# A change to a kernel

A Trainium2 kernel in Tile. Each change is traced through the code before it is run; then its result is given, and at the end why.

## The inputs

From the reference program:

~~~python
D_MODEL = 1024
BATCH = 1
SEQ = 1024
DEPTH = 2
RG_WIDTH = D_MODEL // 2
RG_BLOCKS = 8
RG_BLOCK = RG_WIDTH // RG_BLOCKS
CONV_WIDTH = 4
RG_C = 8.0
GLA_HEADS = 4
GLA_VDIM = D_MODEL // 2
GLA_KDIM = GLA_VDIM // 2
GLA_HK = GLA_KDIM // GLA_HEADS
GLA_HV = GLA_VDIM // GLA_HEADS
GLA_LOWRANK = 16
GLA_GATE_TAU = 16.0
GLA_CHUNK = 64
EVEN_IN = 2 * RG_WIDTH + 2 * GLA_KDIM + 2 * GLA_VDIM + GLA_LOWRANK
MIX_WIDTH = RG_WIDTH + GLA_VDIM
FOX_HEADS = 16
FOX_HD = D_MODEL // FOX_HEADS
FOX_BLOCK = 128
ODD_IN = 4 * D_MODEL + FOX_HEADS
D_FF = 4 * D_MODEL
N_EVEN = (DEPTH + 1) // 2
N_ODD = DEPTH // 2
ALPHA = (2 * DEPTH) ** 0.25
BETA = (8 * DEPTH) ** -0.25
LN_EPS = 1e-5
RMS_EPS = 1e-6
DEPTH_2 = 1
D_MIX = D_MODEL
D_A = D_MIX // 2
D_B = D_MIX - D_A
HEADS_A = 4
HEAD_DIM_A = D_A // HEADS_A
HEADS_B = 8
CHUNK = 128
CONV_B_WIDTH = 31
D_FF_2 = 2816
CONV_F_WIDTH = 3
D_IN = 2 * D_A + 2 * D_B
DEEPNORM_ALPHA = (2.0 * DEPTH_2) ** 0.25
_first_inputs = second_inputs
def setup_inputs(seed=0):
    out = dict(first_inputs(seed))
    for name, value in second_inputs(seed + 1).items():
        if name != "x":
            out[name + "_2"] = value
    return out
def setup_inputs(seed=0):
    import zlib
    import numpy as np
    out = dict(_drawn_inputs(seed))
    spreads = {}
    factors = {'ev_conv_b': 2.803,
     'ev_rg_ba': 44.453,
     'ev_rg_bx': 31.743,
     'ev_gla_w_up': 2.748,
     'ev_gla_b_up': 8.0,
     'ev_gla_norm_g': 6.141,
     'od_b_f': 32.28,
     'od_q_norm_g': 8.0,
     'od_k_norm_g': 8.0,
     'mlp_b1': 3.722,
     'mlp_b2': 2.675,
     'ln1_g_2': 2.69}
    for name, (base, spread) in spreads.items():
        noise = np.random.default_rng([zlib.crc32(name.encode()), seed]).standard_normal(out[name].shape)
        drawn = base * np.exp(spread * noise) if base else spread * noise
        out[name] = __import__('jax').numpy.asarray(drawn.astype(out[name].dtype))
    for name, factor in factors.items():
        out[name] = (out[name] * factor).astype(out[name].dtype)
    return out
~~~

## The kernel

This version passes the check below. Parts that the changes do not touch are left out, as marked.

~~~python
from contextlib import ExitStack
import numpy as np
import concourse.bass as bass
import concourse.tile as tile
from concourse import mybir
from concourse._compat import with_exitstack
F32 = mybir.dt.float32
F32R = mybir.dt.float32r
I32 = mybir.dt.int32
AF = mybir.ActivationFunctionType
ALU = mybir.AluOpType
AX = mybir.AxisListType
ALPHA = 4.0 ** 0.25
ALPHA2 = 2.0 ** 0.25
LN_EPS = 1e-5
RMS_EPS = 1e-6
RSQ = float(0x5F3759DF - (1 << 22) - 2 ** 31)
def _unit_index():
    idx = {}
    def add(name, n):
        for i in range(n):
            idx[name, i] = len(idx)
# ... lines 23 to 38 left out
_UNITS = _unit_index()
_COLS = [
# ... lines 41 to 46 left out
_COFF = {}
_NC = 0
# ... lines 49 to 51 left out
_ROWS = ["lng0", "lng1", "lng2", "lng3", "lnb0", "lnb1", "lnb2", "lnb3", "b2_0", "b2_1",
         "adag0", "adag1", "adag2", "adag3", "bout", "ln1g", "ln1b", "ln2g", "ln2b",
         "glag", "lnag", "lnab", "binv", "bsp"]
_ROFF = {n: i for i, n in enumerate(_ROWS)}
# ... lines 56 to 58 left out
    def fm(w):
        n = w.shape[1] // 128
        return w.reshape(8, 128, n, 128).transpose(2, 1, 0, 3).reshape(n, 128, 1024)
    def tm(w):
        n = w.shape[1] // 256
        return w.reshape(2, 4, 128, n, 256).transpose(3, 0, 2, 1, 4).reshape(2 * n, 128, 1024)
    def rw(w):
        return w.reshape(-1, 128, 1024)
    def cl(v):
        return v.reshape(-1, 128).T
# ... lines 69 to 106 left out
    def r5(v):
        return np.concatenate([v.reshape(-1), z512])
# ... lines 109 to 120 left out
_ORDER = ["x", "wts", "ada", "adag", "cols", "rows", "sfm", "rgw", "wup", "wsp"]
class _Weights:
    def __init__(self, k, plan):
        self.k, self.plan = k, plan
        self.nd = self.ns = self.ng = 0
        self.look = 3
        self.stage, self.done = {}, {}
    def load(self, upto, force=False):
        k = self.k
        while self.nd < min(upto, len(self.plan), self.ns + self.look):
            u = self.plan[self.nd]
            if "src" in u and not force:
                return
            if u.get("direct"):
                self.nd += 1
                continue
            t = k.s4.tile([128, 1024], F32, tag="st", name="st")
            src = k.w_ap[_UNITS[u["key"]]] if "key" in u else u["src"]()
            k.nc.sync.dma_start(out=t, in_=src)
            self.stage[self.nd] = t
            self.nd += 1
    def split(self, upto, soft=False, lo=None):
        k, nc = self.k, self.k.nc
        while self.ns < min(upto, len(self.plan)):
            i = self.ns
            u = self.plan[i]
            if soft and ("dst" in u or "src" in u or u.get("direct") or u.get("gate", lambda: 1)() is None):
                return
            self.load(i + 1, True)
            self.load(i + 3)
            if u.get("direct"):
                self.ns += 1
                continue
            st = self.stage.pop(i)
            if "dst" in u:
                d = u["dst"]()
            else:
                d = k.w8.tile([128, 2, 1024], F32R, tag="w8", name="wu")
            if u.get("gate"):
                nc.gpsimd.tensor_tensor(out=st, in0=st, in1=u["gate"](), op=ALU.mult)
            nc.scalar.copy(d[:, 0, :], st)
            eng = lo or nc.vector
            eng.tensor_tensor(out=d[:, 1, :], in0=st, in1=d[:, 0, :].bitcast(F32), op=ALU.subtract)
            self.done[i] = d
            self.ns += 1
            self.load(i + 4)
    def get(self, key=None, n=1, ahead=1):
        i = self.ng
        if key is not None:
            assert self.plan[i].get("key") == key, (self.plan[i], key)
        self.ng += n
        self.split(i + n)
        self.split(i + n + ahead, True)
        r = [self.done.pop(j) for j in range(i, i + n)]
        return r[0] if n == 1 else r
# ... lines 176 to 178 left out
def tile_net(ctx: ExitStack, tc: tile.TileContext, x, wts, ada, adag, cols, rows, sfm, rgw, wup, wsp, out,
# ... lines 180 to 183 left out
    PS = bass.MemoryType.PSUM
    cst = ctx.enter_context(tc.tile_pool(name="cst", bufs=1))
    sm = ctx.enter_context(tc.tile_pool(name="sm", bufs=4))
    b32 = ctx.enter_context(tc.tile_pool(name="b32", bufs=3))
    k.w8 = w8 = ctx.enter_context(tc.tile_pool(name="w8", bufs=9))
    k.s4 = s4 = ctx.enter_context(tc.tile_pool(name="s4", bufs=3))
    t4 = ctx.enter_context(tc.tile_pool(name="t4", bufs=5))
    psp = ctx.enter_context(tc.tile_pool(name="psp", bufs=3, space=PS))
    pbp = ctx.enter_context(tc.tile_pool(name="pbp", bufs=2, space=PS))
    drm = ctx.enter_context(tc.tile_pool(name="drm", bufs=1, space=bass.MemoryType.DRAM))
    act, dve, pool, pe = nc.scalar, nc.vector, nc.gpsimd, nc.tensor
    def T4(name="t"):
        return t4.tile([128, 1024], F32, tag="t4", name=name)
    def W8(name="w", shape=(128, 2, 1024), dt=F32R):
        return w8.tile(list(shape), dt, tag="w8", name=name)
    def B32(name, shape, dt):
        return b32.tile(list(shape), dt, tag="b32", name=name)
    def PSUM(name="ps"):
        return psp.tile([128, 1024], F32, tag="ps", name=name)
    def PB(name="pb"):
        return pbp.tile([128, 512], F32, tag="pb", name=name)
    def tt(o, a, b, op, eng=None):
        (eng or dve).tensor_tensor(out=o, in0=a, in1=b, op=op)
    def stt(o, a, s, b, op0, op1, eng=None):
        (eng or dve).scalar_tensor_tensor(out=o, in0=a, scalar=s, in1=b, op0=op0, op1=op1)
    def ts(o, a, s1, s2, op0, op1=None, eng=None):
        if op1 is None:
            (eng or dve).tensor_scalar(out=o, in0=a, scalar1=s1, scalar2=None, op0=op0)
        else:
            (eng or dve).tensor_scalar(out=o, in0=a, scalar1=s1, scalar2=s2, op0=op0, op1=op1)
    MUL, ADD, SUB = ALU.mult, ALU.add, ALU.subtract
    d_gate = drm.tile([4, 1024], F32, name="d_gate")
    d_z = [drm.tile([1024, 1024], F32, name=f"d_z{i}") for i in range(2)]
    d_mix = [drm.tile([8, 128, 1024], F32, name=f"d_mix{i}") for i in range(3)]
    d_f = drm.tile([16, 4, 1024], F32, name="d_f")
    col = cst.tile([128, _NC], F32, name="col")
    ident = cst.tile([128, 128], F32, name="ident")
    ones = cst.tile([128, 128], F32, name="ones")
    mod = cst.tile([128, 4, 2, 8], F32, name="mod")
    gb = cst.tile([128, 5, 2, 8], F32, name="gb")
    sc = cst.tile([128, 8], F32, name="sc")
    lsl = cst.tile([128, 4], F32, name="lsl")
    epsc = cst.tile([128, 2], F32, name="epsc")
    idmask = cst.tile([128, 2, 128], F32R, name="idmask")
    mrow = cst.tile([128, 2, 8, 4], F32, name="mrow")
    def C(name, i=0, n=1):
        o = _COFF[name] + i
        return col[:, o:o + n]
    def row_bc(dst, name, n=1024):
        r = _ROFF[name]
        pool.dma_start(out=dst, in_=rows[r:r + 1, 0:n].to_broadcast([128, n]))
    def smt(n, name, dt=F32):
        if n > 8:
            return sm.tile([128, 16], dt, tag="smb", bufs=6, name=name)[:, 0:n]
        return sm.tile([128, 8], dt, tag="sms", bufs=16, name=name)[:, 0:n]
    def rsqrt(v, n, scale, eps, name):
        vh, sh, y, t = smt(n, name + "v"), smt(n, name + "s", I32), smt(n, name + "y"), smt(n, name + "t")
        ts(vh, v, 0.5 * scale, 0.5 * eps, MUL, ADD)
# ... lines 242 to 251 left out
    gate_row = {}
    mixw = {}
    st = _K()
    plan = []
    def W(name, *ii):
        for i in ii:
            plan.append({"key": (name, i)})
    def part(layer, units, name, p, gate, direct=()):
        def dst(what, j):
            def f():
                kk = (layer, p, what)
                if kk not in mixw:
                    mixw[kk] = B32(f"p{what}", (128, 4, 2, 1024), F32R)
                return mixw[kk][:, j]
            return f
        for j, u in enumerate(units):
            d = {"key": (name, u)}
            if p == 0:
                d["dst"] = dst("w", j)
            if gate is not None:
                d["gate"] = lambda: gate_row.get(gate)
            plan.append(d)
        for j, u in enumerate(units):
            d = {"src": (lambda u=u: d_mix[layer][u])}
            if p == 0:
                d["dst"] = dst("m", j)
            if u in direct:
                d = {"direct": True}
            plan.append(d)
    def mlp_plan(l):
        W(f"w1_{l}", 0, 1, 2, 3)
        for c in range(14):
            for j in (0, 1):
                plan.append({"key": (f"w2_{l}", 2 * c + j), "gate": lambda: gate_row.get(2 * l + 1)})
            W(f"w1_{l}", 2 * c + 4, 2 * c + 5) if c < 14 else None
        for j in range(28, 32):
            plan.append({"key": (f"w2_{l}", j), "gate": lambda: gate_row.get(2 * l + 1)})
    W("e_fm", 0, 2, 1, 3)
    W("e_tm", 0, 1, 4, 5)
    W("e_fm", 4, 5, 8)
    W("e_tm", 2, 3)
    W("e_fm", 9)
    W("e_tm", 6, 7)
    W("e_fm", 6, 7, 10, 11)
# ... lines 296 to 321 left out
    ws = _Weights(k, plan)
    bgq = []
    def bg(n=1):
        for _ in range(n):
            if bgq:
                try:
                    next(bgq[0])
                except StopIteration:
                    bgq.pop(0)
    def bg_all():
        while bgq:
            bg()
    def split(dst, src, eng_hi=None, eng_lo=None):
        (eng_hi or act.copy)(dst[:, 0, :], src)
        tt(dst[:, 1, :], src, dst[:, 0, :].bitcast(F32), SUB, eng_lo)
    def fm_mms(ps, w, uT, h):
        o = ps[:, h * 512:(h + 1) * 512]
        for kt in range(8):
            hi, lo = w[:, 0, kt * 128:(kt + 1) * 128], w[:, 1, kt * 128:(kt + 1) * 128]
            pe.matmul(out=o, lhsT=hi, rhs=uT[h][:, 0, kt, :], start=(kt == 0), stop=False)
            pe.matmul(out=o, lhsT=hi, rhs=uT[h][:, 1, kt, :], start=False, stop=False)
            pe.matmul(out=o, lhsT=lo, rhs=uT[h][:, 0, kt, :], start=False, stop=(kt == 7))
            yield
    def run(g):
        for _ in g:
            pass
    pend = []
    def flush():
        while pend:
            pend.pop(0)()
    def fm_unit(key, uT, evac, ahead=1):
        w = ws.get(key, ahead=ahead)
        ps = PSUM()
        run(fm_mms(ps, w, uT, 0))
        flush()
        run(fm_mms(ps, w, uT, 1))
        pend.append(lambda: evac(ps))
    def fm_unit_gen(key, uT, evac, ahead=1):
        w = ws.get(key, ahead=ahead)
        ps = PSUM()
        yield from fm_mms(ps, w, uT, 0)
        yield from fm_mms(ps, w, uT, 1)
        evac(ps)
    def tm_group(key, uT, evac, gen=False):
        wa, wb = ws.get(key, n=2, ahead=1)
        for q in range(2):
# ... lines 368 to 384 left out
            else:
                pend.append(lambda ps=ps, q=q: evac(ps, 4 * q))
    def tile_mms(hs, wsx, t, half=None):
        ps = PSUM()
        n = len(hs)
        for dh in range(2):
            o = ps[:, dh * 512:(dh + 1) * 512]
            for j in range(n):
                hh, hl = hs[j][:, 0, t * 128:(t + 1) * 128], hs[j][:, 1, t * 128:(t + 1) * 128]
                wh, wl = wsx[j][:, 0, dh * 512:(dh + 1) * 512], wsx[j][:, 1, dh * 512:(dh + 1) * 512]
                pe.matmul(out=o, lhsT=hh, rhs=wh, start=(j == 0), stop=False)
                pe.matmul(out=o, lhsT=hh, rhs=wl, start=False, stop=False)
                pe.matmul(out=o, lhsT=hl, rhs=wh, start=False, stop=(j == n - 1))
        return ps
    def add_res(xres, ps, t):
        tt(xres[:, t, :], xres[:, t, :], ps, ADD)
    def ln_fin(s6):
        mv = smt(2, "mv")
        dve.bn_aggr(out=mv, in_=s6)
        y = rsqrt(mv[:, 1:2], 1, 1.0, LN_EPS, "ln")
        nb = smt(1, "nb")
        ts(nb, mv[:, 0:1], y, -1.0, MUL, MUL)
        return y, nb
    def new_uT():
        return [None, None]
    def alloc_u(uT, h):
        uT[h] = B32(f"u{h}", (128, 2, 8, 512), F32R)
    def u_tile(xz, h, kt, uT, G, B, lo=None):
        pb = PB()
        for j in range(4):
            pe.transpose(pb[:, j * 128:(j + 1) * 128], xz[:, 4 * h + j, kt * 128:(kt + 1) * 128], ident)
        uf = T4("uf")[:, 0:512]
        act.activation(out=uf, in_=pb, func=AF.Identity, scale=G[:, kt:kt + 1], bias=B[:, kt:kt + 1])
        act.copy(uT[h][:, 0, kt, :], uf)
        tt(uT[h][:, 1, kt, :], uf, uT[h][:, 0, kt, :].bitcast(F32), SUB, lo)
    def boundary(hs, wsx, xres, G, B, keys, evacs, spill=None):
        uT = new_uT()
        todo = list(range(8))
        n = len(hs)
        for t in range(8):
            ps = PSUM()
            s6 = smt(12, "s6").rearrange("p (a b) -> p a b", b=6)
            if t == 5:
                alloc_u(uT, 0)
            for dh in range(2):
                if t >= 5:
                    for _ in range({(5, 0): 2, (6, 0): 2}.get((t, dh), 1)):
                        u_tile(xres, 0, todo.pop(0), uT, G, B)
                f = slice(dh * 512, (dh + 1) * 512)
                o = ps[:, f]
                for j in range(n):
                    hh, hl = hs[j][:, 0, t * 128:(t + 1) * 128], hs[j][:, 1, t * 128:(t + 1) * 128]
                    pe.matmul(out=o, lhsT=hh, rhs=wsx[j][:, 0, f], start=(j == 0), stop=False)
                    pe.matmul(out=o, lhsT=hh, rhs=wsx[j][:, 1, f], start=False, stop=False)
                    pe.matmul(out=o, lhsT=hl, rhs=wsx[j][:, 0, f], start=False, stop=(j == n - 1))
                if t == 0 and dh == 0:
                    flush()
                xr = xres[:, t, f]
                tt(xr, xr, o, ADD)
                dve.bn_stats(out=s6[:, dh, :], in_=xr)
            y, nb = ln_fin(s6)
            act.activation(out=xres[:, t, :], in_=xres[:, t, :], func=AF.Identity, scale=y, bias=nb)
            if spill is not None:
                pool.dma_start(out=spill[t * 128:(t + 1) * 128, :], in_=xres[:, t, :])
            if t == 3:
                ws.split(ws.ng + 1)
        pss = [PSUM() for _ in range(3)]
        w = [ws.get(keys[0], ahead=0)]
        ws.split(ws.ng + 2, lo=pool)
        run(fm_mms(pss[0], w[0], uT, 0))
        alloc_u(uT, 1)
        todo = list(range(8))
        for i in (1, 2):
            w.append(ws.get(keys[i], ahead=0))
            for c, _ in enumerate(fm_mms(pss[i], w[i], uT, 0)):
                if c % 2 == 0:
                    u_tile(xres, 1, todo.pop(0), uT, G, B)
        run(fm_mms(pss[0], w[0], uT, 1))
        ws.split(ws.ng + 1, True)
        run(fm_mms(pss[1], w[1], uT, 1))
        evacs[0](pss[0])
        run(fm_mms(pss[2], w[2], uT, 1))
        evacs[1](pss[1])
        pend.append(lambda: evacs[2](pss[2]))
        return uT
    def load_gate(s):
        g = T4("gate")
        pool.dma_start(out=g, in_=d_gate[s:s + 1, :].to_broadcast([128, 1024]))
        gate_row[s] = g
# ... lines 474 to 487 left out
    def xprime(xres, alpha, gname, bname, extra):
        gr, cr = xrows(alpha, gname, bname, extra)
        yield
        for t in range(8):
            xr = xres[:, t, :]
            stt(xr, xr, alpha, gr, MUL, MUL)
            tt(xr, xr, cr, ADD)
            yield
    sides = []
    def tick(n=1):
        for s in list(sides):
            s[1] -= n
            while s[1] <= 0:
                try:
                    s[1] += next(s[0]) or 1
                except StopIteration:
                    sides.remove(s)
                    break
    def drive(main):
        for n in main:
            tick(n or 1)
    def drain(*gens):
        while any(not gens or s[0] in gens for s in sides):
            tick()
    def side(g):
        sides.append([g, 0])
        return g
    def fm_g(key, uT, evac, ahead=1, mid=None):
        w = ws.get(key, ahead=ahead)
        ps = PSUM()
        for i, _ in enumerate(fm_mms(ps, w, uT, 0)):
            if i == 3:
                flush()
            yield 1
        if mid:
            mid()
        for _ in fm_mms(ps, w, uT, 1):
            yield 1
        pend.append(lambda: evac(ps))
    def tm_g(key, uT, evac, ahead=1):
        wa, wb = ws.get(key, n=2, ahead=ahead)
        for q in range(2):
            ps = PSUM()
            for j in range(4):
                t = 4 * q + j
# ... lines 533 to 545 left out
            pend.append(lambda ps=ps, q=q: evac(ps, 4 * q))
    def ada_sums(acc, s, g):
        pb = PB() if s == 0 else PSUM()
        for j in range(4):
            pe.matmul(out=pb[:, j:j + 1], lhsT=acc[:, j * 128:(j + 1) * 128], rhs=ones[:, 0:1], start=True, stop=True)
        for w in range(2):
            o = _COFF["adab"] + 16 * s + 8 * w + 2 * g
            stt(mod[:, s, w, 2 * g:2 * g + 2], pb[:, 2 * w:2 * w + 2], float(w), col[:, o:o + 2], ADD, ADD)
    def ada_acc(acc, w, kt):
        if kt == 0:
            ts(acc, w, sc[:, 0:1], None, MUL)
        else:
            stt(acc, w, sc[:, kt:kt + 1], acc, MUL, ADD)
    def ada_side(jobs, step):
        def load(s, g, q):
            t = s4.tile([128, 1024], F32, tag="st", name="sta")
            nc.sync.dma_start(out=t, in_=ada[s, g, q] if g < 4 else adag[s, q])
            return t
        todo = [(s, g, q) for s, g in jobs for q in range(8 if g == 4 else 4)]
        nxt = load(*todo[0])
        yield step
        for i, (s, g, q) in enumerate(todo):
            t = nxt
            if q == 0:
                acc = T4("acc")
            if g == 4:
                ada_acc(acc, t, q)
            else:
                for j in range(2):
                    ada_acc(acc[:, 0:512], t[:, j * 512:(j + 1) * 512], 2 * q + j)
            if i + 1 < len(todo):
                nxt = load(*todo[i + 1])
            yield step
            if g < 4 and q == 3:
                ada_sums(acc[:, 0:512], s, g)
            if g == 3 and q == 3:
                fold(s - 1, s, "lng", 8 * (s - 1), "lnb", 8 * (s - 1))
            if g == 4 and q == 7:
                ps = PSUM()
                for j in range(2):
                    pe.matmul(out=ps[0:1, j * 512:(j + 1) * 512], lhsT=ones[:, 0:1], rhs=acc[:, j * 512:(j + 1) * 512],
                              start=True, stop=True)
                r = acc[0:1, :]
                rr = T4("gr")[0:1, :]
                pool.dma_start(out=rr, in_=rows[_ROFF[f"adag{s}"]:_ROFF[f"adag{s}"] + 1, :])
                stt(r, ps[0:1, :], 1.0, rr, ADD, ADD)
                pool.dma_start(out=d_gate[s:s + 1, :], in_=r)
    def fold(i, s, gname, go, bname, bo):
        tt(gb[:, i, 0, :], C(gname, go, 8), mod[:, s, 1, :], MUL)
        tt(gb[:, i, 1, :], C(bname, bo, 8), mod[:, s, 1, :], MUL)
        tt(gb[:, i, 1, :], gb[:, i, 1, :], mod[:, s, 0, :], ADD)
    def start(keys, evacs):
        nc.sync.dma_start(out=col, in_=cols)
        xin = B32("xin", (128, 8, 1024), F32)
        x3 = x.rearrange("(t p) f -> p t f", p=128)
        def load(g):
            f = slice(g * 256, (g + 1) * 256)
            nc.sync.dma_start(out=xin[:, :, f], in_=x3[:, :, f])
            r = []
            for i in range(2):
                t = W8("ada", (128, 2, 1024), F32)
                nc.sync.dma_start(out=t, in_=ada[0, g, 2 * i:2 * i + 2].rearrange("q p n -> p q n"))
                r.append(t)
            return r
        stage = [load(0)]
        pool.memset(ident, 0.0)
        pool.affine_select(out=ident, in_=ident, compare_op=ALU.not_equal, fill=1.0, base=0, pattern=[[-1, 128]],
                           channel_multiplier=1)
        dve.memset(ones, 1.0)
        dve.memset(epsc[:, 0:1], RMS_EPS)
        dve.memset(epsc[:, 1:2], LN_EPS)
        act.activation(out=sc, in_=C("c", 0, 8), func=AF.Sigmoid)
        tt(sc, sc, C("c", 0, 8), MUL)
        uT = new_uT()
        alloc_u(uT, 0)
        alloc_u(uT, 1)
        pss = [PSUM() for _ in range(3)]
        gens = []
        for g in range(4):
            if g < 3:
                ws.load(g + 1)
                stage.append(load(g + 1))
            acc = T4("acc")[:, 0:512]
            for kt in range(8):
                ada_acc(acc, stage[g][kt // 4][:, kt // 2 % 2, (kt % 2) * 512:(kt % 2) * 512 + 512], kt)
            ada_sums(acc, 0, g)
            if g < 3:
                w = ws.get(keys[g], ahead=0)
                gens += [[fm_mms(pss[g], w, uT, h), 0] for h in range(2)]
            for kt in (2 * g, 2 * g + 1):
                for h in range(2):
                    u_tile(xin, h, kt, uT, mod[:, 0, 1, :], mod[:, 0, 0, :], pool if h else None)
                for q in gens:
                    while q[1] <= kt:
                        next(q[0])
                        q[1] += 1
        for i in range(3):
            evacs[i](pss[i])
        return uT
    def log_decay():
        lam = C("lam", 0, 4)
        e, s, s2, pl = smt(4, "le"), smt(4, "ls"), smt(4, "ls2"), smt(4, "lp")
        stt(e, lam, -1.0, lam, MUL, ALU.min)
        act.activation(out=e, in_=e, func=AF.Exp)
        ts(s, e, 2.0, None, ADD)
# ... lines 651 to 661 left out
    def even():
        P = [_K(), _K()]
# ... lines 664 to 666 left out
        def ev_q(p):
            def f(ps):
                P[p].qk = W8("qk", (128, 2, 1024), F32)
                act.activation(out=P[p].qk[:, 0, :], in_=ps, func=AF.Copy, scale=0.125)
            return f
        def ev_k(p):
            def f(ps):
                act.copy(P[p].qk[:, 1, :], ps)
                ok.add(("k", p))
            return f
        uT = start([("e_fm", 0), ("e_fm", 2), ("e_fm", 1)], [ev_q(0), ev_k(0), ev_q(1)])
# ... lines 678 to 708 left out
        def ev_v(p):
            def f(ps, t0):
                if t0 == 0:
                    P[p].v = W8("v", (128, 8, 256), F32)
                act.copy(P[p].v[:, t0:t0 + 4, :], ps.rearrange("p (a b) -> p a b", b=256))
                if t0:
                    ok.add(("v", p))
            return f
        def ev_g(p):
            def f(ps, t0):
                if t0 == 0:
                    P[p].g = W8("g", (128, 8, 256), F32)
                o = P[p].g[:, t0:t0 + 4, :]
                act.activation(out=o, in_=ps.rearrange("p (a b) -> p a b", b=256), func=AF.Silu)
                pool.tensor_tensor(out=o, in0=o,
                                   in1=grow[:, p * 256:(p + 1) * 256].unsqueeze(1).to_broadcast([128, 4, 256]), op=MUL)
                if t0:
                    ok.add(("g", p))
            return f
        def gla(p):
            X = P[p]
# ... lines 730 to 832 left out
        R = [_K() for _ in range(4)]
        def ev_x(r):
            def f(ps):
                X = R[r]
                X.xc = xc = T4("xc") if r % 2 else wk[:, 0, :]
                act.activation(out=xc, in_=ps, func=AF.Identity, scale=C("convw", 4 * r + 3), bias=C("convb", r))
                for s in (1, 2, 3):
                    stt(xc[:, s:1024], ps[:, 0:1024 - s], C("convw", 4 * r + 3 - s), xc[:, s:1024], MUL, ADD)
                ok.add(("x", r))
            return f
        def rg():
            log_decay()
            for r in range(4):
                X = R[r]
                while ("x", r) not in ok:
                    yield 1
                yield 3
                G2 = W8("rgg", (128, 2, 1024), F32)
                for g in range(2):
                    ps = PSUM()
                    for h in range(2):
                        s = slice(h * 512, (h + 1) * 512)
                        pe.matmul(out=ps[:, s], lhsT=bd[:, r, g, :], rhs=X.xc[:, s], start=True, stop=True)
                    act.activation(out=G2[:, g, :], in_=ps, func=AF.Sigmoid, bias=C(("rgba", "rgbx")[g], r), scale=1.0)
                    yield 2
                rr, ii = G2[:, 0, :], G2[:, 1, :]
                yield 2
                tt(ii, ii, X.xc, MUL)
                yield 1
                a = X.xc
                act.activation(out=a, in_=rr, func=AF.Exp, scale=lsl[:, r:r + 1])
                act.activation(out=rr, in_=rr, func=AF.Tanh, scale=lsl[:, r:r + 1])
                m = T4("rgm")
                act.activation(out=m, in_=a, func=AF.Square)
                yield 6
                stt(rr, m, 1.0, rr, ADD, MUL)
                yield 2
                act.activation(out=rr, in_=rr, func=AF.Sqrt, scale=-1.0)
                yield 3
                tt(ii, ii, rr, MUL)
                dve.tensor_tensor_scan(out=rr, data0=a, data1=ii, initial=0.0, op0=MUL, op1=ADD)
                X.h = rr
                ok.add(("h", r))
                yield 1
        def ev_y(r):
            def f(ps):
                assert ("h", r) in ok or r == 3
                gy = T4("gy")
                act.activation(out=gy, in_=ps, func=AF.Gelu_apprx_tanh)
                if r == 3:
                    drain(rgs)
                tt(gy, R[r].h, gy, MUL)
                if r < 3:
                    pool.dma_start(out=dmix[r], in_=gy)
                else:
                    st.direct = W8("mixd")
                    split(st.direct, gy)
            return f
        def units():
            yield from zlow()
            yield from fm_g(("e_fm", 3), uT, ev_k(1))
            yield from tm_g(("e_tm", 0), uT, ev_v(0))
            yield from tm_g(("e_tm", 4), uT, ev_g(0))
            yield from fm_g(("e_fm", 4), uT, ev_x(0))
            yield from fm_g(("e_fm", 5), uT, ev_x(1))
            yield from fm_g(("e_fm", 8), uT, ev_y(0))
            yield from tm_g(("e_tm", 2), uT, ev_v(1))
            yield from fm_g(("e_fm", 9), uT, ev_y(1))
            yield from tm_g(("e_tm", 6), uT, ev_g(1))
            yield from fm_g(("e_fm", 6), uT, ev_x(2))
            yield from fm_g(("e_fm", 7), uT, ev_x(3))
            load_gate(0)
            yield from fm_g(("e_fm", 10), uT, ev_y(2))
            yield from fm_g(("e_fm", 11), uT, ev_y(3), ahead=0, mid=lambda: ws.split(ws.ng + 4))
        def glas():
            yield from gla(0)
            yield from gla(1)
        side(ada_side([(0, 4), (1, 0), (1, 1), (1, 2), (1, 3), (1, 4)], 8))
        rgs = side(rg())
        side(glas())
        drive(units())
        ws.split(ws.ng + 8)
        flush()
        drain()
    def mixer_tail(loader, alpha, rows_=None):
        w = ws.get(n=8, ahead=0)
        xres = B32("xres", (128, 8, 1024), F32)
        for t in range(8):
            nc.sync.dma_start(out=xres[:, t, :], in_=loader(t))
        gr, cr = xrows(alpha, *rows_) if rows_ else (None, None)
        def ev(ps, t):
            xr = xres[:, t, :]
            if rows_:
                stt(xr, xr, alpha, gr, MUL, MUL)
                tt(xr, xr, cr, ADD)
                tt(xr, xr, ps, ADD)
            else:
                stt(xr, xr, alpha, ps, MUL, ADD)
        prev = None
        for t in range(8):
            ps = tile_mms(w[4:8], w[0:4], t)
            if prev is not None:
                ev(*prev)
            prev = (ps, t)
            if t == 5:
                w2 = fetch_part2()
        ev(*prev)
        return xres, w2
    def fetch_part2():
        i = ws.ng
        ws.ng += 8
        ws.split(i + 8)
        r = []
        for j in range(i, i + 8):
            r.append(st.direct if ws.plan[j].get("direct") else ws.done.pop(j))
        return r
    def mlp_evac(l, f, hs):
        def g(ps):
            h = W8("h")
            r = T4("r")
            act.activation(out=r, in_=ps, func=AF.Relu, bias=C("b1", 32 * l + f), scale=1.0)
            act.activation(out=r, in_=r, func=AF.Square)
            act.copy(h[:, 0, :], r)
            tt(h[:, 1, :], r, h[:, 0, :].bitcast(F32), SUB)
            hs[f] = h
        return g
    def chunk_b(hs2, ws2, xres):
        prev = None
        for t in range(8):
            ps = tile_mms(hs2, ws2, t)
            if t == 0:
                flush()
            bg()
            if t % 3 == 2:
                tick()
            if prev is not None:
                add_res(xres, prev[0], prev[1])
            prev = (ps, t)
        add_res(xres, prev[0], prev[1])
    def mlp(l, uT, xres, hs):
        bg(2)
        fm_unit((f"w1_{l}", 3), uT, mlp_evac(l, 3, hs))
        bg(3)
        for c in range(14):
            w2 = ws.get((f"w2_{l}", 2 * c), n=2, ahead=1)
            flush()
            chunk_b([hs.pop(2 * c), hs.pop(2 * c + 1)], w2, xres)
            for j in (4, 5):
                f = 2 * c + j
                fm_unit((f"w1_{l}", f), uT, mlp_evac(l, f, hs), ahead=(1 if j == 4 else 2))
                tick(2)
        flush()
        w2 = ws.get((f"w2_{l}", 28), n=4, ahead=0)
        return [hs[i] for i in range(28, 32)], w2
    def zip_run(a, na, b, nb):
        ia = ib = 0
        da = db = False
# ... lines 990 to 1001 left out
    def fox(uT, pss):
# ... lines 1003 to 1010 left out
        blk = sm.tile([128, 128], F32, tag="blk", bufs=1, name="blk")
# ... lines 1012 to 1022 left out
        def forget():
# ... lines 1024 to 1050 left out
            pool.dma_start(out=d_f[:, 1, :], in_=b)
        def norm1(ps, dst):
            act.copy(dst, ps)
            sq = T4("sq")
            act.activation(out=sq, in_=ps, func=AF.Square)
            return sq
        def norm2(sq, dst, gcol):
            ps = PSUM()
            for h in range(2):
                s = slice(h * 512, (h + 1) * 512)
                pe.matmul(out=ps[:, s], lhsT=blk, rhs=sq[:, s], start=True, stop=True)
            y0, t = wk[:, 7, :], T4("nt")
            act.activation(out=y0, in_=ps, func=AF.Ln, bias=epsc[:, 0:1], scale=1.0 / 64)
            act.activation(out=y0, in_=y0, func=AF.Exp, scale=-0.5)
            tt(t, y0, y0, MUL)
            stt(t, ps, 64 * RMS_EPS, t, ADD, MUL)
            stt(t, t, 192.0, y0, SUB, MUL)
            stt(dst, dst, gcol, t, MUL, MUL)
# ... lines 1069 to 1072 left out
                def ev(ps, t0):
                    act.copy(v[:, t0:t0 + 4, :, 0:64], ps.rearrange("p (t h d) -> p t h d", t=4, h=4))
# ... lines 1075 to 1100 left out
        def head_tiles(j, h):
            X = _K()
# ... lines 1103 to 1140 left out
        def rowmax_put(X):
            ps = PSUM()
            for t in range(8):
                pe.transpose(ps[0:4, t * 128:(t + 1) * 128], mrow[:, X.h, t, :], ident)
            act.copy(X.A[64:68, 0, :], ps[0:4, :])
# ... lines 1146 to 1153 left out
            def pv(i, p):
                for t in range(i, 8):
                    pe.matmul(out=pb[t // 4][:, (t % 4) * 128:(t % 4) * 128 + 65], lhsT=p[:, t * 128:(t + 1) * 128],
                              rhs=v[:, i, hv, :], start=(i == 0 and t % 4 == 0), stop=(i == t), skip_group_check=True)
# ... lines 1158 to 1181 left out
        def attend(j):
            X = [head_tiles(j, 0)]
# ... lines 1184 to 1222 left out
    def second(uT, pss):
# ... lines 1224 to 1232 left out
        wsT = sm.tile([128, 4, 128], F32, tag="blk4", bufs=1, name="wsT") if False else W8("wsT", (128, 4, 128), F32)
        pa = {}
        def ev_a(r):
            def f(ps):
                pa[r] = ps
            return f
        def conv(r):
            x_, acc = wk[:, r, :], wk[:, 4 + r, :]
            act.activation(out=acc, in_=x_, func=AF.Identity, scale=C("c31", 31 * r + 30), bias=C("c31b", r))
            yield
            for s in range(1, 31):
                stt(acc[:, s:1024], x_[:, 0:1024 - s], C("c31", 31 * r + 30 - s), acc[:, s:1024], MUL, ADD)
                yield
        def ev_gb(r):
            def f(ps):
                s_ = T4("sg")
                act.activation(out=s_, in_=ps, func=AF.Sigmoid, bias=C("bing", r), scale=1.0)
                stt(wk[:, r, :], pa.pop(r), C("bina", r), s_, ADD, MUL)
                bgq.append(conv(r))
            return f
        V = [None, None]
        def ev_v(g):
            V[g] = W8("v", (128, 8, 256), F32)
            def f(ps, t0):
                def bc(i):
                    return r3[:, i, 256 * g:256 * g + 256].unsqueeze(1).to_broadcast([128, 4, 256])
                p3 = ps.rearrange("p (a b) -> p a b", b=256)
                o = V[g][:, t0:t0 + 4, :]
                b0 = T4("vb").rearrange("p (a b) -> p a b", b=256)
                tt(b0, p3, bc(0), ADD)
                act.activation(out=o, in_=b0, func=AF.Gelu)
                mv = smt(16, "mva").rearrange("p (a b) -> p a b", b=2)
                for i in range(8):
                    s6 = smt(6, "s6a")
                    zz = V[g][:, t0 + i // 2, (i % 2) * 128:(i % 2) * 128 + 128]
                    dve.bn_stats(out=s6, in_=zz)
                    dve.bn_aggr(out=mv[:, i, :], in_=s6)
                y = rsqrt(mv[:, :, 1], 8, 1.0, LN_EPS, "va")
                for i in range(8):
                    zz = V[g][:, t0 + i // 2, (i % 2) * 128:(i % 2) * 128 + 128]
                    ts(zz, zz, mv[:, i, 0:1], y[:, i:i + 1], SUB, MUL)
                pool.tensor_tensor(out=o, in0=o, in1=bc(1), op=MUL)
                pool.tensor_tensor(out=o, in0=o, in1=bc(2), op=ADD)
            return f
        ua = {}
        def ev_u(r):
            def f(ps):
                u_ = ua[r] = T4("ua")
                act.activation(out=u_, in_=ps, func=AF.Gelu, bias=C("binu", r), scale=1.0)
            return f
        def spatial(r):
            ps = PSUM()
            for c in range(8):
                pe.matmul(out=ps[:, c * 128:(c + 1) * 128], lhsT=V[r // 2][:, c, (r % 2) * 128:(r % 2) * 128 + 128],
                          rhs=wsT[:, r, :], start=True, stop=True)
            s_ = W8("sv", (128, 2, 1024), F32)[:, 0, :]
            s3 = s_.rearrange("p (c t) -> p c t", c=8)
            tt(s3, ps.rearrange("p (c t) -> p c t", c=8),
               r3[:, 3, r * 128:(r + 1) * 128].unsqueeze(1).to_broadcast([128, 8, 128]), ADD)
            tt(s_, s_, ua.pop(r), MUL)
            pool.dma_start(out=d_mix[2][r], in_=s_)
        pa[0], pa[1] = pss[0], pss[2]
        ev_gb(0)(pss[1])
        ps = PB()
# ... lines 1297 to 1317 left out
        ps = PSUM()
# ... lines 1319 to 1342 left out
    def ffn(bargs, xres):
        hs = {}
        ga = {}
        def conv3(ps, f):
            a = T4("c3")
            act.activation(out=a, in_=ps, func=AF.Identity, scale=C("cfw", 3 * f + 2), bias=C("cfb", f))
            stt(a[:, 1:1024], ps[:, 0:1023], C("cfw", 3 * f + 1), a[:, 1:1024], MUL, ADD)
            stt(a[:, 2:1024], ps[:, 0:1022], C("cfw", 3 * f), a[:, 2:1024], MUL, ADD)
            return a
        def ev_g(f):
            def g(ps):
                a = ga[f] = conv3(ps, f)
                act.activation(out=a, in_=a, func=AF.Silu)
            return g
        def ev_v(f):
            def g(ps):
                a = conv3(ps, 22 + f)
                b = ga.pop(f)
                tt(a, a, b, MUL)
                hs[f] = W8("h")
                split(hs[f], a)
            return g
        uT = boundary(*bargs, [ev_g(0), ev_v(0), ev_g(1)])
# ... lines 1366 to 1372 left out
        for c in range(9):
# ... lines 1374 to 1376 left out
            for f in (2 * c + 4, 2 * c + 5):
                if f < 22:
                    fm_unit(("up", f), uT, ev_g(f))
                    fm_unit(("up", 22 + f), uT, ev_v(f), ahead=(1 if f % 2 == 0 else 2))
        flush()
        w2 = ws.get(("dn", 18), n=4, ahead=0)
        return [hs[i] for i in range(18, 22)], w2
    def finish(hs, wsx, xres):
        rr2 = B32("orow", (128, 2, 1024), F32)
        row_bc(rr2[:, 0, :], "ln2g")
        row_bc(rr2[:, 1, :], "ln2b")
        n = len(hs)
        for t in range(8):
            ps = PSUM()
            s6 = smt(12, "s6").rearrange("p (a b) -> p a b", b=6)
            for dh in range(2):
                f = slice(dh * 512, (dh + 1) * 512)
                o = ps[:, f]
                for j in range(n):
                    hh, hl = hs[j][:, 0, t * 128:(t + 1) * 128], hs[j][:, 1, t * 128:(t + 1) * 128]
                    pe.matmul(out=o, lhsT=hh, rhs=wsx[j][:, 0, f], start=(j == 0), stop=False)
                    pe.matmul(out=o, lhsT=hh, rhs=wsx[j][:, 1, f], start=False, stop=False)
                    pe.matmul(out=o, lhsT=hl, rhs=wsx[j][:, 0, f], start=False, stop=(j == n - 1))
                if t == 0 and dh == 0:
                    flush()
                tt(xres[:, t, f], xres[:, t, f], o, ADD)
                dve.bn_stats(out=s6[:, dh, :], in_=xres[:, t, f])
            y, nb = ln_fin(s6)
            for dh in range(2):
                f = slice(dh * 512, (dh + 1) * 512)
                xr = xres[:, t, f]
                eng = pool if dh else dve
# ... lines 1409 to 1412 left out
    def dump_tile(ap3):
        for t in range(8):
            nc.sync.dma_start(out=dump[t * 128:(t + 1) * 128, :], in_=ap3[:, t, :])
    def early(name, hs, w2, xres):
        if stop != name:
            return False
        for t in range(8):
            ps = tile_mms(hs, w2, t)
            add_res(xres, ps, t)
        for t in range(8):
            nc.sync.dma_start(out=dump[t * 128:(t + 1) * 128, :], in_=xres[:, t, :])
        return True
    with tc.manual_schedule():
        ws.look = 2
        even()
        xres, w2 = mixer_tail(lambda t: x[t * 128:(t + 1) * 128, :], ALPHA)
        if early("even", w2[4:8], w2[0:4], xres):
            return
        def mlp_sub(l):
            hs = {}
            i = 2 * l
            uT = boundary(w2[4:8], w2[0:4], xres, gb[:, i, 0, :], gb[:, i, 1, :], [(f"w1_{l}", i) for i in range(3)],
                          [mlp_evac(l, f, hs) for f in range(3)])
            load_gate(i + 1)
            bgq.append(xprime(xres, ALPHA, f"lng{i}", f"lnb{i}", (f"b2_{l}", i + 1)))
            return mlp(l, uT, xres, hs)
        side(ada_side([(s, g) for s in (2, 3) for g in range(5)], 4))
        hs, w2 = mlp_sub(0)
        drain()
        ws.look = 3
        if early("mlp0", hs, w2, xres):
            return
        pss = [None] * 3
        def keep(i):
            def f(ps):
                pss[i] = ps
            return f
        keeps = [keep(i) for i in range(3)]
        uT = boundary(hs, w2, xres, gb[:, 1, 0, :], gb[:, 1, 1, :], [("o_fm", 0), ("o_fm", 8), ("o_fm", 16)], keeps,
                      spill=d_z[0])
        flush()
        fox(uT, pss)
        load_gate(2)
        xres, w2 = mixer_tail(lambda t: d_z[0][t * 128:(t + 1) * 128, :], ALPHA, ("lng1", "lnb1", None))
        if early("fox", w2[4:8], w2[0:4], xres):
            return
        hs, w2 = mlp_sub(1)
        if early("mlp1", hs, w2, xres):
            return
        uT = boundary(hs, w2, xres, C("lng", 24, 8), C("lnb", 24, 8), [("s_fm", 4), ("s_fm", 8), ("s_fm", 5)], keeps,
                      spill=d_z[1])
        flush()
        second(uT, pss)
        xres, w2 = mixer_tail(lambda t: d_z[1][t * 128:(t + 1) * 128, :], ALPHA2, ("lng3", "lnb3", ("bout",)))
        if early("second", w2[4:8], w2[0:4], xres):
            return
        hs, w2 = ffn((w2[4:8], w2[0:4], xres, C("ln1g", 0, 8), C("ln1b", 0, 8), [("up", 0), ("up", 22), ("up", 1)]),
                     xres)
        finish(hs, w2, xres)
def kernel(**inputs):
# ... lines 1473 to 1477 left out
    for name in _ORDER:
        a = np.ascontiguousarray(lay[name])
        arrays[f"in_{name}_dram"] = a
        args.append(nc.dram_tensor(f"in_{name}_dram", a.shape, mybir.dt.from_np(a.dtype), kind="ExternalInput").ap())
    args.append(nc.dram_tensor("out_0_dram", (1024, 1024), F32, kind="ExternalOutput").ap())
# ... lines 1483 to 1487 left out
~~~

## The check

Each version is built for the chip and then run in the instruction-level simulator with its race detector on. The run must end, and the outputs must be finite and agree with the reference within bounds. A version can fail by a data race, a semaphore race, a deadlock, NaN or inf, wrong values, a read of memory that it has not written, or a refusal by the build. The simulator fills memory that was never written with NaN and refuses most reads of bytes that still belong to an earlier tile. Tile gives a tile its slot at its first write; tiles of one tag take their slots in the order in which the code first writes them, while other ready work may be reordered; a deadlock over slots is found when the kernel is built.

## Change 1, to the kernel above

~~~diff
--- before.py
+++ after.py
@@ -124,7 +124,7 @@
         self.k, self.plan = k, plan
         self.nd = self.ns = self.ng = 0
         self.look = 3
-        self.stage, self.done = {}, {}
+        self.stage, self.done, self.gated = {}, {}, set()
     def load(self, upto, force=False):
         k = self.k
         while self.nd < min(upto, len(self.plan), self.ns + self.look):
@@ -139,6 +139,13 @@
             k.nc.sync.dma_start(out=t, in_=src)
             self.stage[self.nd] = t
             self.nd += 1
+            self.gate(self.nd - 2)
+    def gate(self, i):
+        u = self.plan[i] if i in self.stage else {}
+        if "gate" in u and u["gate"]() is not None and i not in self.gated:
+            st = self.stage[i]
+            self.k.nc.gpsimd.tensor_tensor(out=st, in0=st, in1=u["gate"](), op=ALU.mult)
+            self.gated.add(i)
     def split(self, upto, soft=False, lo=None):
         k, nc = self.k, self.k.nc
         while self.ns < min(upto, len(self.plan)):
@@ -151,13 +158,13 @@
             if u.get("direct"):
                 self.ns += 1
                 continue
+            self.gate(i)
+            assert "gate" not in u or i in self.gated
             st = self.stage.pop(i)
             if "dst" in u:
                 d = u["dst"]()
             else:
                 d = k.w8.tile([128, 2, 1024], F32R, tag="w8", name="wu")
-            if u.get("gate"):
-                nc.gpsimd.tensor_tensor(out=st, in0=st, in1=u["gate"](), op=ALU.mult)
             nc.scalar.copy(d[:, 0, :], st)
             eng = lo or nc.vector
             eng.tensor_tensor(out=d[:, 1, :], in0=st, in1=d[:, 0, :].bitcast(F32), op=ALU.subtract)
@@ -257,27 +264,21 @@
         for i in ii:
             plan.append({"key": (name, i)})
     def part(layer, units, name, p, gate, direct=()):
-        def dst(what, j):
+        def dst(j):
             def f():
-                kk = (layer, p, what)
+                kk = (layer, p)
                 if kk not in mixw:
-                    mixw[kk] = B32(f"p{what}", (128, 4, 2, 1024), F32R)
+                    mixw[kk] = B32(f"pw{p}", (128, 4, 2, 1024), F32R)
                 return mixw[kk][:, j]
             return f
+        ww = []
         for j, u in enumerate(units):
-            d = {"key": (name, u)}
-            if p == 0:
-                d["dst"] = dst("w", j)
+            d = {"key": (name, u), "dst": dst(j)}
             if gate is not None:
                 d["gate"] = lambda: gate_row.get(gate)
-            plan.append(d)
-        for j, u in enumerate(units):
-            d = {"src": (lambda u=u: d_mix[layer][u])}
-            if p == 0:
-                d["dst"] = dst("m", j)
-            if u in direct:
-                d = {"direct": True}
-            plan.append(d)
+            ww.append(d)
+        mm = [{"direct": True} if u in direct else {"src": (lambda u=u: d_mix[layer][u])} for u in units]
+        plan.extend(mm + ww if p == 0 else ww + mm)
     def mlp_plan(l):
         W(f"w1_{l}", 0, 1, 2, 3)
         for c in range(14):
@@ -419,10 +420,9 @@
         tt(uT[h][:, 1, kt, :], uf, uT[h][:, 0, kt, :].bitcast(F32), SUB, lo)
     def boundary(hs, wsx, xres, G, B, keys, evacs, spill=None):
         uT = new_uT()
-        todo = list(range(8))
+        todo, norm = list(range(8)), []
         n = len(hs)
         for t in range(8):
-            ps = PSUM()
             s6 = smt(12, "s6").rearrange("p (a b) -> p a b", b=6)
             if t == 5:
                 alloc_u(uT, 0)
@@ -430,8 +430,10 @@
                 if t >= 5:
                     for _ in range({(5, 0): 2, (6, 0): 2}.get((t, dh), 1)):
                         u_tile(xres, 0, todo.pop(0), uT, G, B)
+                if dh == 0 and norm:
+                    norm.pop()()
                 f = slice(dh * 512, (dh + 1) * 512)
-                o = ps[:, f]
+                o = PSUM()[:, 0:512]
                 for j in range(n):
                     hh, hl = hs[j][:, 0, t * 128:(t + 1) * 128], hs[j][:, 1, t * 128:(t + 1) * 128]
                     pe.matmul(out=o, lhsT=hh, rhs=wsx[j][:, 0, f], start=(j == 0), stop=False)
@@ -443,9 +445,14 @@
                 tt(xr, xr, o, ADD)
                 dve.bn_stats(out=s6[:, dh, :], in_=xr)
             y, nb = ln_fin(s6)
-            act.activation(out=xres[:, t, :], in_=xres[:, t, :], func=AF.Identity, scale=y, bias=nb)
-            if spill is not None:
-                pool.dma_start(out=spill[t * 128:(t + 1) * 128, :], in_=xres[:, t, :])
+            def z(t=t, y=y, nb=nb):
+                act.activation(out=xres[:, t, :], in_=xres[:, t, :], func=AF.Identity, scale=y, bias=nb)
+                if spill is not None:
+                    pool.dma_start(out=spill[t * 128:(t + 1) * 128, :], in_=xres[:, t, :])
+            if 3 < t < 7:
+                norm.append(z)
+            else:
+                z()
             if t == 3:
                 ws.split(ws.ng + 1)
         pss = [PSUM() for _ in range(3)]
@@ -460,7 +467,7 @@
                 if c % 2 == 0:
                     u_tile(xres, 1, todo.pop(0), uT, G, B)
         run(fm_mms(pss[0], w[0], uT, 1))
-        ws.split(ws.ng + 1, True)
+        ws.split(ws.ng + 1, True, lo=pool)
         run(fm_mms(pss[1], w[1], uT, 1))
         evacs[0](pss[0])
         run(fm_mms(pss[2], w[2], uT, 1))
@@ -512,8 +519,10 @@
     def side(g):
         sides.append([g, 0])
         return g
-    def fm_g(key, uT, evac, ahead=1, mid=None):
+    def fm_g(key, uT, evac, ahead=1, pre=None, mid=None):
         w = ws.get(key, ahead=ahead)
+        if pre:
+            pre()
         ps = PSUM()
         for i, _ in enumerate(fm_mms(ps, w, uT, 0)):
             if i == 3:
@@ -608,6 +617,7 @@
                 r.append(t)
             return r
         stage = [load(0)]
+        ws.load(1)
         pool.memset(ident, 0.0)
         pool.affine_select(out=ident, in_=ident, compare_op=ALU.not_equal, fill=1.0, base=0, pattern=[[-1, 128]],
                            channel_multiplier=1)
@@ -621,20 +631,26 @@
         alloc_u(uT, 1)
         pss = [PSUM() for _ in range(3)]
         gens = []
-        for g in range(4):
-            if g < 3:
-                ws.load(g + 1)
-                stage.append(load(g + 1))
+        def sums(g):
             acc = T4("acc")[:, 0:512]
             for kt in range(8):
                 ada_acc(acc, stage[g][kt // 4][:, kt // 2 % 2, (kt % 2) * 512:(kt % 2) * 512 + 512], kt)
+            return acc
+        stage.append(load(1))
+        acc = sums(0)
+        for g in range(4):
             ada_sums(acc, 0, g)
             if g < 3:
                 w = ws.get(keys[g], ahead=0)
                 gens += [[fm_mms(pss[g], w, uT, h), 0] for h in range(2)]
+                ws.load(g + 2)
+                if g < 2:
+                    stage.append(load(g + 2))
+                acc = sums(g + 1)
             for kt in (2 * g, 2 * g + 1):
                 for h in range(2):
-                    u_tile(xin, h, kt, uT, mod[:, 0, 1, :], mod[:, 0, 0, :], pool if h else None)
+                    u_tile(xin, h, kt, uT, mod[:, 0, 1, :], mod[:, 0, 0, :], pool)
+            for kt in (2 * g, 2 * g + 1):
                 for q in gens:
                     while q[1] <= kt:
                         next(q[0])
@@ -903,15 +919,15 @@
             yield from fm_g(("e_fm", 7), uT, ev_x(3))
             load_gate(0)
             yield from fm_g(("e_fm", 10), uT, ev_y(2))
-            yield from fm_g(("e_fm", 11), uT, ev_y(3), ahead=0, mid=lambda: ws.split(ws.ng + 4))
+            ws.look = 3
+            yield from fm_g(("e_fm", 11), uT, ev_y(3), ahead=0, pre=lambda: ws.split(ws.ng + 4), mid=lambda: ws.split(ws.ng + 8))
         def glas():
             yield from gla(0)
             yield from gla(1)
-        side(ada_side([(0, 4), (1, 0), (1, 1), (1, 2), (1, 3), (1, 4)], 8))
+        side(ada_side([(0, 4), (1, 0), (1, 1), (1, 2), (1, 3), (1, 4)], 6))
         rgs = side(rg())
         side(glas())
         drive(units())
-        ws.split(ws.ng + 8)
         flush()
         drain()
     def mixer_tail(loader, alpha, rows_=None):
@@ -929,23 +945,18 @@
             else:
                 stt(xr, xr, alpha, ps, MUL, ADD)
         prev = None
+        i = ws.ng
         for t in range(8):
-            ps = tile_mms(w[4:8], w[0:4], t)
+            ps = tile_mms(w[0:4], w[4:8], t)
             if prev is not None:
                 ev(*prev)
             prev = (ps, t)
-            if t == 5:
-                w2 = fetch_part2()
+            ws.split(min(ws.ns + 1, i + (4 if t < 4 else 8)))
         ev(*prev)
-        return xres, w2
-    def fetch_part2():
-        i = ws.ng
+        ws.split(i + 8)
         ws.ng += 8
-        ws.split(i + 8)
-        r = []
-        for j in range(i, i + 8):
-            r.append(st.direct if ws.plan[j].get("direct") else ws.done.pop(j))
-        return r
+        r = [st.direct if ws.plan[j].get("direct") else ws.done.pop(j) for j in range(i, i + 8)]
+        return xres, r
     def mlp_evac(l, f, hs):
         def g(ps):
             h = W8("h")
@@ -963,7 +974,7 @@
             if t == 0:
                 flush()
             bg()
-            if t % 3 == 2:
+            if t == 5:
                 tick()
             if prev is not None:
                 add_res(xres, prev[0], prev[1])
@@ -1387,11 +1398,10 @@
         row_bc(rr2[:, 1, :], "ln2b")
         n = len(hs)
         for t in range(8):
-            ps = PSUM()
             s6 = smt(12, "s6").rearrange("p (a b) -> p a b", b=6)
             for dh in range(2):
                 f = slice(dh * 512, (dh + 1) * 512)
-                o = ps[:, f]
+                o = PSUM()[:, 0:512]
                 for j in range(n):
                     hh, hl = hs[j][:, 0, t * 128:(t + 1) * 128], hs[j][:, 1, t * 128:(t + 1) * 128]
                     pe.matmul(out=o, lhsT=hh, rhs=wsx[j][:, 0, f], start=(j == 0), stop=False)
@@ -1436,7 +1446,8 @@
             load_gate(i + 1)
             bgq.append(xprime(xres, ALPHA, f"lng{i}", f"lnb{i}", (f"b2_{l}", i + 1)))
             return mlp(l, uT, xres, hs)
-        side(ada_side([(s, g) for s in (2, 3) for g in range(5)], 4))
+        ws.look = 2
+        side(ada_side([(s, g) for s in (2, 3) for g in range(5)], 1))
         hs, w2 = mlp_sub(0)
         drain()
         ws.look = 3
~~~

### Trace

1. Hunks in order.
- `_Weights`: gate multiply moves to `gate(i)`, run one load late or at split; new set `gated`.
- `part`: part 0 becomes activations then weights, part 1 weights then activations. Weights always get a b32 `pw{p}`; activations take w8 tags.
- `boundary`: one psp tile per half, `z` deferred for t=4..6, soft split's low half on pool.
- `fm_g`: `pre` callback.
- `start`: `ws.load(1)`, ada sums one group early, all `u_tile` low halves on pool, matmuls after both kt.
- `units`/`even`: `look = 3` before e_fm 11, `pre` splits 4, `mid` splits 8, ada step 6.
- `mixer_tail`: operand order swapped, part 2 split one per tile, `fetch_part2` gone.
- `chunk_b` ticks once; `finish` gets per-half psp tiles; `ws.look = 2` and step 1 for the second ada side.

2. Gate. First load: `nd` becomes 1, `gate(-1)`; `-1 in self.stage` is false, so `{}` and no gating. Middle: load of i gates i-1 if still staged. Could an entry be gated twice? `i not in self.gated` closes it. Could it be gated never? `split` calls `self.gate(i)` before the pop, and the assert stops a missing row. A soft split still returns on a None gate. The multiply is SBUF to SBUF on GpSimd, legal.

3. Operand pairing. Part 0 entries: 4 activations, 4 weights. `tile_mms(w[0:4], w[4:8], t)` takes activations as `hs`. Part 1: weights, then activations; callers use `w2[4:8]` as hs and `w2[0:4]` as weights. Index j follows `units` in both lists. `dst` returns `[128, 2, 1024]` slices in F32R, as the matmuls index. Pairing is right. `direct` yields `st.direct` inside the same list position.

4. b32 has 3 slots. In even, u0 and u1 are live at e_fm 11 with one further tile. `mid` runs after `fm_mms(ps, w, uT, 0)`, so u0's last read is already emitted when pw0 is first written; this is where the old code first wrote its weight tile as well, by the line `mid=lambda: ws.split(ws.ng + 4)`. In mixer_tail: pw0, xres, pw1 make 3. In boundary, u0 is allocated at t=5; pw0's last read was in mixer_tail, so xres, pw1, u0. After t=7 pw1 is finished and u1 takes it. Three at every point.

5. w8 in mixer_tail, 9 slots. Part 0 activations 4, part 1 activations 4 (layer 0: three plus the direct tile). The old code held up to 8 part 1 tiles there while `xrows` results were live, so at most one w8 belongs to `xrows` in a layer where all eight go to w8: 4+4+1 = 9. It fits. Loop check: t=0..3 split weights up to i+4, t=4..7 the activations up to i+8, then `ws.split(i + 8)` closes the count.

6. w8 at `pre`. Is there room for four more tiles while GLA and RG still run? ev_x(2) flushes at i=3 of e_fm 7; rg needs 22 ticks per r, so r=2 ends about tick 9 of e_fm 10 and r=3 writes its `G2` about tick 12. At `pre` the live tiles are G2 of r=2 (its reader ev_y(2) is pending until i=3 of e_fm 11), G2 of r=3, and the e_fm 11 weight: 3. With four activations that is 7, leaving 2. `P[1].qk`, `.v`, `.g` would be three more if gla(1) were still reading all of them. The body of `gla` is left out, so its end cannot be placed. This suspicion stays open; if it held, the fourth copy would need a slot whose last reader is written later, a build deadlock.

7. Are the `pre` sources written? The part calls are left out. ev_y(0) and ev_y(1) have been flushed before e_fm 11, ev_y(2) has not. The old split of all eight ran before `flush(); drain()`, so part 0 could not depend on the final drain, but a unit 2 in part 0 would now be read before its write. Which units part 0 holds is not visible, nor when gla(0) ends. Open, not shown.

8. s4 with `look = 3`. Three staged weights fill three slots; a staged ada tile would be a fourth. The first ada side has 8+16+8 = 32 items at step 6: 33 × 6 = 198 ticks. Before e_fm 11 there are eight fm units of 16 ticks, 128, plus zlow and four tm groups, whose yields are left out. A tm group's PE work (two weights) is twice an fm unit's, which would give about 256 if yields follow the work. At the old step 8 the total would be 264, so step 6 would end before the raise. Not fully provable.
For the second side, `look = 2` is set before `side`; the first tick is in `mlp`, after boundary's splits drained staging to at most 2. Two plus one ada tile is 3, since `nxt = load(...)` follows the `ada_acc` that frees the old one.

9. `start` by hand. Loads 0 and 1 take 4 w8; `sums(0)` frees two. g=0: one weight and load 2, 5 live plus reuse. g=1: second weight, load 3, stage 1 gone after `sums(1)`. g=2: three weights plus at most stages 2 and 3, 7. `if g < 2` gives loads 2 and 3; `acc = sums(g + 1)` gives 1, 2, 3; g=3 uses the last. `ada_sums(acc, 0, g)` writes mod columns 2g, 2g+1 before `u_tile` reads them. xin columns of group g come from `load(g)`. The generators catch up to kt after u_tiles of that kt. psp holds exactly `pss`; ada sums with s=0 use `PB`. `u_tile`'s pool operands are `uf` and uT, both SBUF; PSUM `pb` is read only by ScalarE. The Trainium skill bars GpSimd from PSUM, and no such operand appears.

10. `boundary`. t=3 runs z at once (`3 < t` false), so rows 0..3 are normalised before h=0 u_tiles. z(4) runs at t=5, z(5) at 6, z(6) at 7, z(7) at once; all before u1's tiles read rows 4..7. Defaults bind t, y, nb. Small tiles: about 6 sms per t against 16, and z is emitted before the next t allocates its own. Spill follows its own activation.

11. Per-half psp tiles. Each `o` is 512 fp32, one 2 KiB bank, with its own start and stop. Two halves rotate over three slots; each is read by `tt(xr, xr, o, ADD)` before reuse. At t=0 a pending evacuation, if there were one, would hold one more, total 2 when flushed. `finish` is alike; its left-out tail is not guessed.

12. Soft splits in fox and second still stop on "src" or "dst"; any hard split in their left-out lines would now meet activations first. Nothing printed shows one.

13. Weighing. Nothing printed proves a fault. The riskiest new access is the `pre` split: four w8 tiles and DRAM reads before ev_y(2) flushes; the count of 7 plus GLA's tiles is the nearest to failure, and would be a slot deadlock at build. The step change to 6 is consistent with ada ending before the `look = 3` raise. The forecast is a pass, with deadlock the chief alternative.

Verdict before the run: it passes the check (chance of passing: 64 in 100).

### Result

The version passed the check.

## Why change 1 passed

A near version deadlocked:

~~~text
DeadlockException: Deadlock detected!
Tile sta_7376 (needed by I-7377, InstDMACopy from kernel.py::564) is waiting for a slot of tag 'st' of pool 's4' (bufs=3); all of that tag's slots are held by st_7298, st_7368, st_7373.
If the tiles on a line above must be live at the same time, raise bufs= for their tag or give some of them another tag.
  line 1486, in kernel: with tile.TileContext(nc) as tc:
~~~

From that version to this one:

~~~diff
--- before.py
+++ after.py
@@ -421,5 +421,5 @@
     def boundary(hs, wsx, xres, G, B, keys, evacs, spill=None):
         uT = new_uT()
-        todo = list(range(8))
+        todo, norm = list(range(8)), []
         n = len(hs)
         for t in range(8):
@@ -431,4 +431,6 @@
                     for _ in range({(5, 0): 2, (6, 0): 2}.get((t, dh), 1)):
                         u_tile(xres, 0, todo.pop(0), uT, G, B)
+                if dh == 0 and norm:
+                    norm.pop()()
                 f = slice(dh * 512, (dh + 1) * 512)
                 o = PSUM()[:, 0:512]
@@ -444,7 +446,12 @@
                 dve.bn_stats(out=s6[:, dh, :], in_=xr)
             y, nb = ln_fin(s6)
-            act.activation(out=xres[:, t, :], in_=xres[:, t, :], func=AF.Identity, scale=y, bias=nb)
-            if spill is not None:
-                pool.dma_start(out=spill[t * 128:(t + 1) * 128, :], in_=xres[:, t, :])
+            def z(t=t, y=y, nb=nb):
+                act.activation(out=xres[:, t, :], in_=xres[:, t, :], func=AF.Identity, scale=y, bias=nb)
+                if spill is not None:
+                    pool.dma_start(out=spill[t * 128:(t + 1) * 128, :], in_=xres[:, t, :])
+            if 3 < t < 7:
+                norm.append(z)
+            else:
+                z()
             if t == 3:
                 ws.split(ws.ng + 1)
@@ -461,5 +468,5 @@
                     u_tile(xres, 1, todo.pop(0), uT, G, B)
         run(fm_mms(pss[0], w[0], uT, 1))
-        ws.split(ws.ng + 1, True)
+        ws.split(ws.ng + 1, True, lo=pool)
         run(fm_mms(pss[1], w[1], uT, 1))
         evacs[0](pss[0])
@@ -968,5 +975,5 @@
                 flush()
             bg()
-            if t % 3 == 2:
+            if t == 5:
                 tick()
             if prev is not None:
@@ -1440,5 +1447,6 @@
             bgq.append(xprime(xres, ALPHA, f"lng{i}", f"lnb{i}", (f"b2_{l}", i + 1)))
             return mlp(l, uT, xres, hs)
-        side(ada_side([(s, g) for s in (2, 3) for g in range(5)], 4))
+        ws.look = 2
+        side(ada_side([(s, g) for s in (2, 3) for g in range(5)], 1))
         hs, w2 = mlp_sub(0)
         drain()
~~~

The deciding point is tag `st`, `bufs=3`, shared by weight staging and the ada tiles. `load` runs at most `self.look` units past `self.ns`, and a staged weight keeps its slot until `split` reads it. `ada_side` adds one tile: its next `load` follows the `ada_acc` that reads the last one.

Change 1 sets `ws.look = 3` before `("e_fm", 11)`. In the near version nothing lowers it before the second `side(ada_side(...))`. Three staged weights then fill the tag, and a `sta` tile is the fourth. The message says this: `sta_7376` waits while `st_7298`, `st_7368`, `st_7373` hold all three. The weights' reads come later in code order, which `tc.manual_schedule()` fixes on each engine, and behind work that itself waits for `sta_7376`, so no slot frees.

The line that keeps it right is `ws.look = 2` before the second side: two weights plus one ada tile make 3. Starting at look 3 does no harm, because `boundary` splits units before the first `tick`, which comes in `mlp`.

The original was protected by `ws.look = 2` before `even()`, raised only after `drain()`. Step 1 and the single tick do not decide it: with look 2 the sum is 3 at any step. The first side is unchanged between the two versions, so the deadlock is likely in the second; the message names no loop trip. The rule comes from the code and the message.

On a chip. No chip run of this version is shown, and a pass in the simulator leaves that open.

The trace in hindsight. The forecast was right. Step 8 decided it: "Two plus one ada tile is 3"; the near version's fault is the same sum with three weights, which is 4.

Step 9 is loose, though true as a bound, in "three weights plus at most stages 2 and 3, 7": `sums(2)` already ran at g=1, so g=2 holds three weights and stage 3, which is 5.

Step 13 calls the `pre` split "the nearest to failure", but in this case tag `st` is at 3 of 3, and it failed in the near version.

The pass settles, for build and simulator, the doubts left open in steps 6 (w8 at `pre`), 7 (unit order) and 8 (first ada side under look 3). All three rested on left-out lines, as did step 5's `xrows` count and step 12. No second fault was asserted.

To carry over. When a change raises a prefetch depth that shares a pool tag with another stream, add staged tiles and the other stream's live tile against `bufs` in every later phase, and find the line that lowers the depth before that stream's first load.
